# A change to a kernel

A Trainium2 kernel in Tile for eight cores. Each change is traced through the code before it is run; then its result is given, and at the end why.

## The inputs

From the reference program:

~~~python
D_MODEL = 2048
BATCH = 1
SEQ = 256
DEPTH = 2
HEAD_DIM = 128
N_RET_HEADS = D_MODEL // (2 * HEAD_DIM)
N_NA_HEADS = D_MODEL // (2 * HEAD_DIM)
N_DIFF_HEADS = D_MODEL // (2 * HEAD_DIM)
N_X_HEADS = 4
X_HEAD_DIM = 128
N_MEM = 256
GRID_W = 64
NA_WIN_ROWS = 8
NA_WIN_COLS = 16
RET_CHUNK = 128
ATTN_BLOCK = 128
FFN_HIDDEN = -((-8 * D_MODEL) // (3 * 256)) * 256
RMS_EPS = 1e-6
kernel_name = "hybrid_retention_na_diffattn_encoder"
~~~

The reference program's inputs, by name, type and shape, before any split over the cores:

~~~text
x: bfloat16 [1, 256, 2048]
mem: bfloat16 [1, 256, 2048]
norm_mix_g: bfloat16 [2, 2048]
norm_xattn_g: bfloat16 [2, 2048]
norm_mem_g: bfloat16 [2, 2048]
norm_ffn_g: bfloat16 [2, 2048]
w_in_ab: bfloat16 [1, 2048, 7168]
ret_decay_fwd: bfloat16 [1, 8]
ret_decay_bwd: bfloat16 [1, 8]
ret_out_g: bfloat16 [1, 128]
na_q_g: bfloat16 [1, 128]
na_k_g: bfloat16 [1, 128]
na_rpb: bfloat16 [1, 8, 15, 31]
w_out_ab: bfloat16 [1, 2048, 2048]
w_in_c: bfloat16 [1, 2048, 6144]
diff_q_g: bfloat16 [1, 128]
diff_k_g: bfloat16 [1, 128]
lambda_q1: bfloat16 [1, 128]
lambda_k1: bfloat16 [1, 128]
lambda_q2: bfloat16 [1, 128]
lambda_k2: bfloat16 [1, 128]
diff_out_g: bfloat16 [1, 256]
w_out_c: bfloat16 [1, 2048, 2048]
w_xq: bfloat16 [2, 2048, 512]
w_xkv: bfloat16 [2, 2048, 1024]
w_xo: bfloat16 [2, 512, 2048]
xq_g: bfloat16 [2, 128]
xk_g: bfloat16 [2, 128]
w_ffn_in: bfloat16 [2, 2048, 11264]
w_ffn_out: bfloat16 [2, 5632, 2048]
~~~

## The kernel

This version passes the check below. Parts that the changes do not touch are left out, as marked.

~~~python
import math
import numpy as np
import concourse.bass as bass
from concourse import mybir
BF = mybir.dt.bfloat16
F16 = mybir.dt.float16
F32 = mybir.dt.float32
AF = mybir.ActivationFunctionType
OP = mybir.AluOpType
AX = mybir.AxisListType
GROUPS = [list(range(8))]
ALL = ("core_a", "core_b", "hbm")
EPS = 1e-6
D = 2048
SC = 128 ** -0.5
LAM_INIT = 0.8 - 0.6 * math.exp(-0.3)
def input_shard_spec():
    return {
        "na_rpb": (None, ALL, None, None),
        "ret_decay_fwd": (None, ALL),
        "ret_decay_bwd": (None, ALL),
        "w_out_ab": (None, None, ALL),
        "w_out_c": (None, None, ALL),
        "w_xq": (None, None, ("core_a", "core_b")),
        "w_xkv": (None, None, ALL),
        "w_xo": (None, None, ALL),
        "w_ffn_out": (None, None, ALL),
    }
def kernel(tc, ins, outs):
    from contextlib import ExitStack
    nc = tc.nc
    es = ExitStack()
    with es:
        wp = es.enter_context(tc.sbuf_pool(name="wp", bufs=1))
        cp = es.enter_context(tc.sbuf_pool(name="cp", bufs=1))
# ... lines 36 to 43 stand in the diff
        self.parts = parts
    def __getitem__(self, k):
        return self.parts[k[1] // 4][k[0], k[1] % 4, k[2], k[3]]
def _body(tc, nc, ins, outs, wp, cp, ap_, tp, t1p, pa, pt):
    V, S, P, SY, PE = nc.vector, nc.scalar, nc.gpsimd, nc.sync, nc.tensor
    pid_s = SY.partition_id()
    pid_t = PE.partition_id()
    pid_v = V.partition_id()
# ... lines 52 to 58 stand in the diff
                d.ins,
                loads[-depth].ins.name,
                mybir.DependencyInfo(mybir.DependencyClass.Sync, mybir.DependencyReason.DATA),
                reason="pace",
            )
        loads.append(d)
    def acc(n=256):
        return pa.tile([128, n], F32, name="acc")
    def psm(shape, dt=F32):
        return pt.tile(shape, dt, name="psm")
    def tmp(shape, dt, name):
        if shape[-1] == 1 or shape == [128, 2]:
            return tp.tile(shape, dt, name=name)
        return t1p.tile(shape, dt, name=name, tag="t1")
    yb = wp.tile([128, 22528], BF, name="yb", tag="w_fi")
    hbs = [ap_.tile([128, 6144], BF, name=f"hb{t}", tag=f"hall{t}") for t in range(2)]
    bf_view = lambda o, n: yb[:, o:o + n]
    ident_np = np.eye(128, dtype=np.float32)
    j2 = np.zeros((128, 128), np.float32)
    for r in range(2):
        for c in range(64):
            j2[r * 64 + c, r * 64 + 63 - c] = 1.0
# ... lines 81 to 89 left out
    cst = cp.tile([128, 320], F32, name="cst")
    SY.dma_start(out=cst[:], in_=cst_d[:, :])
    xt = yb[:, 0:4096].rearrange("p (t d) -> p t d", t=2)
    for t in range(2):
        SY.dma_start(out=xt[:, t, :], in_=ins["x"][0][t * 128:(t + 1) * 128, :])
    ident = cst[:, 0:128]
    identb = cp.tile([128, 128], BF, name="identb")
    V.tensor_copy(identb[:], ident)
    identh = cp.tile([128, 128], F16, name="identh")
    V.tensor_copy(identh[:], ident)
    maskb = cp.tile([128, 64], BF, name="maskb")
    V.tensor_copy(maskb[:], cst[:, 256:320])
    j2b = cp.tile([128, 128], BF, name="j2b")
    V.tensor_copy(j2b[:], cst[:, 128:256])
    ones = cp.tile([128, 128], F32, name="ones")
    V.memset(ones[:], 1.0)
    ones128 = cp.tile([128, 128], F32, name="ones128")
    V.memset(ones128[:], 1.0 / 128)
    eps = cp.tile([128, 1], F32, name="eps")
    V.memset(eps[:], EPS)
    graw = cp.tile([32, 256], BF, name="graw")
    SY.dma_start(out=graw[0:8, :], in_=ins["norm_mix_g"][0].rearrange("(r c) -> r c", c=256))
    SY.dma_start(out=graw[8:24, :], in_=ins["norm_mem_g"].rearrange("l (r c) -> (l r) c", c=256))
    SY.dma_start(out=graw[24:25, :], in_=ins["norm_mix_g"][1:2, bass.ds(pid_s * 256, 256)])
    SY.dma_start(out=graw[25:27, :], in_=ins["norm_xattn_g"][:, bass.ds(pid_s * 256, 256)])
    SY.dma_start(out=graw[27:29, :], in_=ins["norm_ffn_g"][:, bass.ds(pid_s * 256, 256)])
    gT = cp.tile([128, 2, 32], F32, name="gT")
    for i in range(2):
        g_ps = psm([128, 32], BF)
        PE.transpose(g_ps[:, 0:29], graw[0:29, i::2], identb[0:29, 0:29])
        V.tensor_copy(gT[:, i, 0:29], g_ps[:, 0:29])
    w_ab = wp.tile([128, 8, 2, 7, 128], BF, name="w_ab", tag="w_in")
    w_ab_v = ins["w_in_ab"][0].rearrange("(r p i) (t h c) -> t p r i h c", p=128, i=2, t=7, h=8)
    def load_ab(t):
        for i in range(2):
            wload(w_ab[:, :, i, t, :], w_ab_v[t][:, :, i, bass.ds(pid_s, 1), :].rearrange("p r h c -> p r (h c)"))
    load_ab(5)
    load_ab(4)
    hg = cp.tile([16, 128], BF, name="hg")
    rows = [ins["ret_out_g"], ins["na_q_g"], ins["na_k_g"], ins["diff_q_g"], ins["diff_k_g"], ins["xq_g"], ins["xk_g"]]
    o = 0
    for rr in rows:
        n = rr.shape[0]
        P.dma_start(out=hg[o:o + n, :], in_=rr[:, :])
        o += n
    P.dma_start(out=hg[9:11, :], in_=ins["diff_out_g"][0].rearrange("(e p) -> e p", e=2))
    for k, nm in enumerate(("lambda_q1", "lambda_k1", "lambda_q2", "lambda_k2")):
        P.dma_start(out=hg[11 + k:12 + k, :], in_=ins[nm][:, :])
    traw = cp.tile([128, 2, 4, 64], BF, name="traw")
    for r in range(4):
        P.dma_start(
            out=traw[(r % 2) * 64:(r % 2) * 64 + 64, r // 2, :, :],
            in_=bass.AP(ins["na_rpb"], (7 - r) * 31 + 15 - 63, [[1, 64], [31, 4], [1, 64]]),
        )
    dec = cp.tile([128, 2], BF, name="dec")
    P.dma_start(out=dec[:, 0:1], in_=bass.AP(ins["ret_decay_fwd"], 0, [[0, 128], [1, 1]]))
    P.dma_start(out=dec[:, 1:2], in_=bass.AP(ins["ret_decay_bwd"], 0, [[0, 128], [1, 1]]))
    slope = cp.tile([128, 1], F32, name="slope")
    P.dma_start(out=slope[:], in_=slope_d[bass.ds(pid_p, 1), :, :].rearrange("o p q -> p (o q)"))
    def rstd_cols(ms, tag, nt=2):
        ln = tmp([128, 2], F32, "rs_ln")
        S.activation(ln[:, 0:nt], ms, AF.Ln, bias=eps[:], scale=1.0 / D)
        rc = ap_.tile([128, 2], F32, name="rc_" + tag)
        S.activation(rc[:, 0:nt], ln[:, 0:nt], AF.Exp, scale=-0.5)
        rb = ap_.tile([128, 128 * nt], F32, name="rb_" + tag, tag=f"rb{nt}", bufs=2)
        b_ps = psm([128, 128 * nt])
        for t in range(nt):
            dg = tmp([128, 128], F32, "rs_dg")
            V.tensor_scalar(dg[:], ident, rc[:, t:t + 1], None, OP.mult)
# ... lines 159 to 169 stand in the diff
        S.activation(sq[:], src, AF.Square)
        ss = psm([128, n])
        PE.matmul(ss[:], ones128[:], sq[:], start=True, stop=True)
        r = tmp([128, n], F32, "hn_r%d" % n)
        S.activation(r[:], ss[:], AF.Ln, bias=eps[:])
        S.activation(r[:], r[:], AF.Exp, scale=-0.5)
        V.scalar_tensor_tensor(out, src, gcol, r[:], OP.mult, OP.mult)
    def softmax(src, dt, name, n=128, scale=None):
        nm = tmp([128, 1], F32, "sm_nm")
        V.reduce_max(nm[0:n, :], src, axis=AX.X, negate=True)
        if scale is not None:
            V.tensor_tensor(nm[0:n, :], nm[0:n, :], scale, OP.mult)
        p = tmp([128, 256], dt, name)
        sm = tmp([128, 1], F32, "sm_s")
        kw = {} if scale is None else {"scale": scale}
        S.activation(p[0:n, :], src, AF.Exp, bias=nm[0:n, :], accum_out=sm[0:n, :], **kw)
        ri = tmp([128, 1], F32, "sm_r")
        V.reciprocal(ri[0:n, :], sm[0:n, :])
        return p, ri
    def diag(ri, dt, n=128):
        dg = tmp([128, 128], dt, "sm_dg")
        V.tensor_scalar(dg[0:n, 0:n], cst[0:n, 0:n], ri[0:n, :], None, OP.mult)
        return dg
    def exchange(pairs):
        with tc.collective(replica_groups=GROUPS, shared_outs=[d for d, _, _ in pairs], sems=len(pairs)) as cc:
            incs = []
            for (dst, src, pat), sem in zip(pairs, cc.sems):
                incs.append(cc.remote_dma_broadcast_einops(dst, src, remote_sem=sem, repeat=pat))
            for (dst, src, pat), sem, inc in zip(pairs, cc.sems, incs):
                cc.wait_inc(sem, inc, acquire=[dst])
    def transposed(src, dsts, gidx_list):
        outs_ = []
        dsts = iter(dsts)
        for (gi, split, dt) in gidx_list:
            hi, lo = next(dsts), (next(dsts) if split else None)
            hi, lo = [
                z if z is None or isinstance(z, _Split) else z.bitcast(dt).rearrange("p (r i f) -> p r i f", r=8, i=2)
                for z in (hi, lo)
            ]
            outs_.append((gi, hi, lo))
        for r in range(8):
            for i in range(2):
                ps = psm([128, 256], BF)
                for t in range(2):
# ... lines 214 to 220 stand in the diff
    AI = [(r, i) for r in range(8) for i in range(2)]
    def proj_fm(ps, w_of, xs, sl=slice(None)):
        n = len(AI) * len(xs)
        k = 0
        for (r, i) in AI:
            for x_ in xs:
                PE.matmul(ps, w_of(r, i), x_[:, r, i, sl], start=k == 0, stop=k == n - 1)
                k += 1
    def proj_tm(ps, w_of, xs, t):
        n = len(AI) * len(xs)
        k = 0
        for (r, i) in AI:
            for x_ in xs:
                PE.matmul(ps, x_[:, r, i, t * 128:(t + 1) * 128], w_of(r, i), start=k == 0, stop=k == n - 1)
                k += 1
    xhl = [ap_.tile([128, 4096], BF, name=f"xhl{t}", tag=f"xa{t}") for t in range(2)]
    (xh, xl), = transposed(xt, [xhl[0][:], xhl[1][:]], [(0, True, BF)])
    msx = token_ms(xt, "x0")
    rcx, rbx = rstd_cols(msx[:], "x0")
    hgT = cp.tile([128, 16], F32, name="hgT")
    h_ps = psm([128, 32], BF)
    PE.transpose(h_ps[:, 0:15], hg[0:15, :], identb[0:15, 0:15])
    V.tensor_copy(hgT[:, 0:15], h_ps[:, 0:15])
    G_RET, G_NQ, G_NK, G_DQ, G_DK, G_XQ, G_XK, G_DO = 0, 1, 2, 3, 4, 5, 7, 9
    sgT = cp.tile([128, 16], F32, name="sgT")
    V.tensor_scalar(sgT[:, 0:15], hgT[:, 0:15], SC, None, OP.mult)
    kfT = cp.tile([128, 2], F32, name="kfT")
    V.tensor_tensor(kfT[:], hgT[:, 7:9], sgT[:, 5:7], OP.mult)
    ogT = cp.tile([128, 2], F32, name="ogT")
    V.tensor_scalar(ogT[:], hgT[:, 9:11], 1.0 - LAM_INIT, None, OP.mult)
    load_ab(6)
    mt = yb[:, 8192:12288].rearrange("p (t d) -> p t d", t=2)
    for t in range(2):
        SY.dma_start(out=mt[:, t, :], in_=ins["mem"][0][t * 128:(t + 1) * 128, :])
# ... lines 255 to 257 left out
    SY.dma_start(out=xo_raw, in_=ins["x"][0][:, bass.ds(pid_s * 256, 256)].rearrange("(t p) c -> p t c", p=128))
    w_kv = [wp.tile([128, 8, 2, 128], BF, name=f"w_kv{l}", tag="w_fo", bufs=3) for l in range(2)]
    for l in range(2):
        wload(w_kv[l][:], ins["w_xkv"][l].rearrange("(r p i) c -> p r i c", p=128, i=2))
    w_oab = wp.tile([128, 16, 256], BF, name="w_oab")
    for a in range(0, 16, 8):
        wload(w_oab[:, a:a + 8, :], ins["w_out_ab"][0][a * 128:(a + 8) * 128].rearrange("(a p) c -> p a c", p=128))
    def load_x(l):
        w_xq = wp.tile([128, 8, 2, 128], BF, name=f"w_xq{l}", tag="w_xq")
        w_xo = wp.tile([128, 4, 256], BF, name=f"w_xo{l}", tag="w_xo")
        wload(w_xq[:], ins["w_xq"][l].rearrange("(r p i) c -> p r i c", p=128, i=2))
        wload(w_xo[:], ins["w_xo"][l].rearrange("(h p) c -> p h c", p=128))
        return w_xq, w_xo
    w_x = load_x(0)
    def load_ffn_in(l):
        w = wp.tile([128, 8, 2, 1408], BF, name=f"w_fi{l}", tag="w_fi")
        v = ins["w_ffn_in"][l].rearrange("(r p i) (t h c) -> t p r i h c", p=128, i=2, t=2, h=8)
        for r in range(8):
            gsrc = v[0][:, r, :, bass.ds(pid_s, 1), :].rearrange("p i h c -> p i (h c)")
            usrc = v[1][:, r, :, bass.ds(pid_s, 1), :].rearrange("p i h c -> p i (h c)")
            wload(w[:, r, :, 0:704], gsrc)
            wload(w[:, r, :, 768:1408], usrc[:, :, 0:640])
            wload(w[:, r, :, 704:768], usrc[:, :, 640:704])
        return w
    def load_ffn_out(l):
        ws = []
        for r in range(8):
            if r < 3:
                w = wp.tile([128, 6, 256], BF, name=f"w_fo{l}", tag="w_fo", bufs=3)
            elif r == 7:
                w = ap_.tile([128, 6, 256], BF, name=f"w_fo{l}_{r}", tag="kvm")
            else:
                if r % 2 == 1:
                    w2 = ap_.tile([128, 2, 6, 256], BF, name=f"w_fo{l}_{r}", tag=("oan", "oar")[r // 2 - 1])
                w = w2[:, 1 - r % 2]
            P.memset(w[64:128, 5, :], 0.0)
            wload(w[:, 0:5, :], ins["w_ffn_out"][l][r * 704:r * 704 + 640].rearrange("(c p) n -> p c n", p=128))
            wload(w[0:64, 5, :], ins["w_ffn_out"][l][r * 704 + 640:r * 704 + 704])
            ws.append(w)
        return ws
    w_fi = load_ffn_in(0)
    xres = ap_.tile([128, 2, 256], F32, name="xres0", tag="xres", bufs=2)
    for i in range(2):
        ps = psm([128, 256], BF)
        for t in range(2):
            PE.transpose(ps[:, t * 128:(t + 1) * 128], xo_raw[:, t, i::2], identb[:])
        V.tensor_copy(xres[:, i, :], ps[:])
    def abw(t):
        return lambda r, i: w_ab[:, r, i, t, :]
    def evac_fm(t, name, scale=None):
        ps = acc()
        proj_fm(ps[:], abw(t), (xh, xl))
        q = (tmp if name in ("nk", "nq", "rg") else lambda a, b, c: ap_.tile(a, b, name=c))([128, 256], F32, name)
        if scale is None:
            V.tensor_tensor(q[:], ps[:], rbx[:], OP.mult)
        else:
            V.scalar_tensor_tensor(q[:], ps[:], scale, rbx[:], OP.mult, OP.mult)
        return q
    def evac_tm(t, name):
        ps = acc()
        for kb in range(2):
            proj_tm(ps[:, kb * 128:(kb + 1) * 128], abw(t), (xh, xl), kb)
        v = ap_.tile([128, 2, 128], F32, name=name)
        for kb in range(2):
            S.activation(v[:, kb, :], ps[:, kb * 128:(kb + 1) * 128], AF.Copy, scale=rcx[:, kb:kb + 1])
        return v
    def split_send(dst_hi, dst_lo, src):
        S.activation(dst_hi, src, AF.Copy)
        V.tensor_tensor(dst_lo, src, dst_hi, OP.subtract)
    nk = evac_fm(5, "nk")
    nkn = ap_.tile([128, 256], F32, name="nkn")
    headnorm(nk[:], hgT[:, G_NK:G_NK + 1], nkn[:])
    nq = evac_fm(4, "nq")
    nqn = ap_.tile([128, 256], F32, name="nqn")
    headnorm(nq[:], sgT[:, G_NQ:G_NQ + 1], nqn[:])
    nv = evac_tm(6, "nv")
    dmn = cp.tile([128, 2], F32, name="dmn")
    V.tensor_scalar(dmn[:], dec[:], 0.0, None, OP.min)
    dmx = cp.tile([128, 2], F32, name="dmx")
    V.tensor_scalar(dmx[:], dec[:], 0.0, None, OP.max)
    dab = cp.tile([128, 2], F32, name="dab")
    V.tensor_tensor(dab[:], dmn[:], dmx[:], OP.subtract)
    dex = cp.tile([128, 2], F32, name="dex")
    S.activation(dex[:], dab[:], AF.Exp)
    dln = cp.tile([128, 2], F32, name="dln")
    S.activation(dln[:], dex[:], AF.Ln, bias=ones[:, 0:1])
    lg = cp.tile([128, 2], F32, name="lg")
    V.tensor_tensor(lg[:], dmn[:], dln[:], OP.subtract)
    nlg = cp.tile([128, 2], F32, name="nlg")
    V.tensor_scalar(nlg[:], lg[:], -1.0, None, OP.mult)
    nio = yb[:, 4096:5120].bitcast(F32).rearrange("p (t d) -> p t d", t=2)
    P.iota(nio, [[-128, 2], [1, 256]], base=0, channel_multiplier=-1, allow_small_or_imprecise_dtypes=True)
    de = yb[:, 5120:6144].bitcast(F32).rearrange("p (t d) -> p t d", t=2)
    V.tensor_scalar(de, nio, 0.0, lg[:, 0:1], OP.max, OP.mult)
    de2 = yb[:, 6144:7168].bitcast(F32).rearrange("p (t d) -> p t d", t=2)
    V.tensor_scalar(de2, nio, 0.0, nlg[:, 1:2], OP.min, OP.mult)
    V.tensor_tensor(de, de, de2, OP.add)
    dmat = cp.tile([128, 2, 256], F32, name="dmat")
    S.activation(dmat[:], de, AF.Exp)
    nslope = cp.tile([128, 1], F32, name="nslope")
    V.tensor_scalar(nslope[:], slope[:], -1.0, None, OP.mult)
# ... lines 359 to 367 stand in the diff
    for h in range(2):
        lp = psm([128, 4, 64])
        PE.matmul(lp[:], j2b[:], traw[:, h, :, :], start=True, stop=False)
        PE.matmul(lp[:], identb[:], maskb[:].unsqueeze(1).to_broadcast([128, 4, 64]), start=False, stop=False)
        PE.matmul(lp[:], nqn[:, h * 128:(h + 1) * 128], nkn[:], start=False, stop=True)
        p_, ri = softmax(lp[:].rearrange("p a b -> p (a b)"), F32, "na_p")
        dg = diag(ri, F32)
        tps = psm([128, 2, 128])
        for kb in range(2):
            PE.matmul(tps[:, kb, :], p_[:, kb * 128:(kb + 1) * 128], dg[:], start=True, stop=True)
        pts = tmp([128, 2, 128], F32, "na_pt")
        V.tensor_copy(pts[:], tps[:])
        on_ps = psm([128, 128])
        for kb in range(2):
            PE.matmul(on_ps[:], nv[:, kb, :], pts[:, kb, :], start=kb == 0, stop=kb == 1)
        split_send(osn[:, h, 0, :], osn[:, h, 1, :], on_ps[:])
        exchange([(oan[:, h], osn[:, h], "R p l f -> S p R l f")])
    rk = evac_fm(1, "rk", SC)
    rq = evac_fm(0, "rq")
    am = ap_.tile([128, 2, 256], F32, name="am")
    for kb in range(2):
        sp = psm([128, 256])
        PE.matmul(sp[:], rk[:, kb * 128:(kb + 1) * 128], rq[:], start=True, stop=True)
        V.tensor_tensor(am[:, kb, :], sp[:], dmat[:, kb, :], OP.mult)
    rg = evac_fm(3, "rg")
    ge = ap_.tile([128, 256], F32, name="ge")
    S.activation(ge[:], rg[:], AF.Exp, scale=-1.0)
    V.tensor_scalar(ge[:], ge[:], 1e30, None, OP.min)
    S.activation(ge[:], ge[:], AF.Ln, bias=ones[:, 0:1])
    S.activation(ge[:], ge[:], AF.Exp, scale=-1.0)
    V.scalar_tensor_tensor(ge[:], ge[:], hgT[:, G_RET:G_RET + 1], rg[:], OP.mult, OP.mult)
    rv = evac_tm(2, "rv")
    osr = ap_.tile([128, 2, 2, 128], F16, name="osr")
    oar = ap_.tile([128, 2, 8, 2, 128], F16, name="oar", tag="oar")
    for h in range(2):
        hs = slice(h * 128, (h + 1) * 128)
        or_ps = psm([128, 128])
        for kb in range(2):
            PE.matmul(or_ps[:], rv[:, kb, :], am[:, kb, hs], start=kb == 0, stop=kb == 1)
        sq = tmp([128, 128], F32, "r_sq")
        S.activation(sq[:], or_ps[:], AF.Square)
        og = tmp([128, 128], F32, "r_og")
        V.tensor_tensor(og[:], or_ps[:], ge[:, hs], OP.mult)
        ss = psm([128, 128])
        PE.matmul(ss[:], ones128[:], sq[:], start=True, stop=True)
        r = tmp([128, 128], F32, "r_r")
        S.activation(r[:], ss[:], AF.Ln, bias=eps[:])
        S.activation(r[:], r[:], AF.Exp, scale=-0.5)
        V.tensor_tensor(og[:], og[:], r[:], OP.mult)
        split_send(osr[:, h, 0, :], osr[:, h, 1, :], og[:])
        exchange([(oar[:, h], osr[:, h], "R p l f -> S p R l f")])
    kvs = [tmp([128, 256], (F32, F16)[l], f"kvs{l}") for l in range(2)]
    for l, xs in ((0, (mh0, ml0)), (1, (mh1,))):
        ps = acc()
        proj_fm(ps[:], lambda r, i: w_kv[l][:, r, i, :], xs)
        V.tensor_tensor(kvs[l][:], ps[:], rbm[:], OP.mult)
    kva = [
        ap_.tile([128, 8, 256], F32, name="kva0", tag="hall1"),
# ... lines 426 to 433 stand in the diff
            V.tensor_copy(z[:, q_, :], kva[l][:, bass.ds(pid_v // 2 + 4 * q_, 1), :].rearrange("p o f -> p (o f)"))
        kn = ap_.tile([128, 256], dt, name=f"xkn{l}")
        headnorm(z[:, 0, :], kfT[:, l:l + 1], kn[:])
        xk.append(kn)
        vps = psm([128, 2, 128], dt)
        for kb in range(2):
            PE.transpose(vps[:, kb, :], z[:, 1, kb * 128:(kb + 1) * 128], ident if l == 0 else identh[:])
        vv = ap_.tile([128, 2, 128], dt, name=f"xvv{l}")
# ... lines 442 to 473 stand in the diff
        sa = ap_.tile([128, 8, 1], F32, name="sa" + tag)
        exchange([
# ... lines 476 to 486 stand in the diff
        qps = psm([128, 64])
        tok = bass.ds((pid_t % 2) * 64, 64)
        k = 0
        for (r, i) in AI:
# ... lines 491 to 519 stand in the diff
        os_ = ap_.tile([128, nl, 64], F16, name=f"xos{tag}{t}", tag="xos", bufs=2)
        if split:
            split_send(os_[:, 0, :], os_[:, 1, :], ops[:])
        else:
# ... lines 524 to 541 stand in the diff
                ps = acc(128)
                lin(ps[:], 640)
                V.tensor_tensor(gu[0:64, 0, :], ps[0:64, :], rb[0:64, :], OP.mult)
                S.activation(gu[0:64, 1, :], ps[64:128, :], AF.Copy)
                V.tensor_tensor(gu[0:64, 1, :], gu[0:64, 1, :], rb[0:64, :], OP.mult)
            else:
                n = 128
                ps = pa.tile([128, 2, 128], F32, name="acc")
                lin(ps[:, 0, :], c * 128)
                lin(ps[:, 1, :], 768 + c * 128)
                V.tensor_tensor(gu[:], ps[:], rb[:].unsqueeze(1).to_broadcast([128, 2, 128]), OP.mult)
            sg = tmp([128, 128], F32, "f_s")
            S.activation(sg[0:n, :], gu[0:n, 0, :], AF.Exp, scale=-1.0)
            V.tensor_tensor(gu[0:n, 1, :], gu[0:n, 1, :], gu[0:n, 0, :], OP.mult)
# ... lines 556 to 582 stand in the diff
        for r in range(0, 8, 4):
            for i in range(2):
                wload(
                    w_c[:, r:r + 4, i, t * 256:(t + 1) * 256],
# ... lines 587 to 606 stand in the diff
    l_ps = psm([128, 2])
    PE.matmul(l_ps[:], ones[:], lpr[:], start=True, stop=True)
    lex = cp.tile([128, 2], F32, name="lex")
    S.activation(lex[:], l_ps[:], AF.Exp)
# ... lines 611 to 643 stand in the diff
            PE.matmul(lp[:], identb[:], ali[:, h, :], start=True, stop=False)
            PE.matmul(lp[:], dq[:, c, TS[h]], dk[:, c, :], start=False, stop=True)
            p_, ri = softmax(lp[:], F16, f"d_p{c}")
            if c == 1:
# ... lines 648 to 665 stand in the diff
        dr = tmp([128, 128], F32, "dr")
        S.activation(dr[:], ss[:], AF.Ln, bias=eps[:], scale=0.5)
        S.activation(dr[:], dr[:], AF.Exp, scale=-0.5)
# ... lines 669 to 685 stand in the diff
            tps = psm([128, 128])
# ... lines 687 to 698 stand in the diff
~~~

## The check

Each version is built for the chip and then run in the instruction-level simulator with its race detector on. The run must end, and the outputs must be finite and agree with the reference within bounds. A version can fail by a data race, a semaphore race, a deadlock, NaN or inf, wrong values, a read of memory that it has not written, or a refusal by the build. The simulator fills memory that was never written with NaN and refuses most reads of bytes that still belong to an earlier tile. Tile gives a tile its slot at its first write; tiles of one tag take their slots in the order in which the code first writes them, while other ready work may be reordered; a deadlock over slots is found when the kernel is built.

## Change 1, to the kernel above

~~~diff
--- before.py
+++ after.py
@@ -36,8 +36,8 @@
         ap_ = es.enter_context(tc.sbuf_pool(name="ap", bufs=1))
         tp = es.enter_context(tc.sbuf_pool(name="tp", bufs=2))
         t1p = es.enter_context(tc.sbuf_pool(name="t1p", bufs=9))
-        pa = es.enter_context(tc.psum_pool(name="pa", bufs=4))
-        pt = es.enter_context(tc.psum_pool(name="pt", bufs=4))
+        pa = es.enter_context(tc.psum_pool(name="pa", bufs=3))
+        pt = es.enter_context(tc.psum_pool(name="pt", bufs=5))
         _body(tc, nc, ins, outs, wp, cp, ap_, tp, t1p, pa, pt)
 class _Split:
     def __init__(self, parts):
@@ -52,7 +52,7 @@
     pid_p = P.partition_id()
     S.preload_act_table_set("natural_log_exp_and_others")
     loads = []
-    def wload(out, in_, depth=4):
+    def wload(out, in_, depth=3):
         d = SY.dma_start(out=out, in_=in_)
         if len(loads) >= depth:
             tc.add_manual_dep(
@@ -159,11 +159,18 @@
             PE.matmul(b_ps[:, t * 128:(t + 1) * 128], ones[:], dg[:], start=True, stop=True)
         V.tensor_copy(rb[:], b_ps[:])
         return rc, rb
+    last_copy = [None]
     def token_ms(src, tag):
         ms = ap_.tile([128, 2], F32, name="ms_" + tag)
         for t in range(2):
             jk = yb[:, 20480:22528]
-            S.activation(jk, src[:, t, :], AF.Square, accum_out=ms[:, t:t + 1])
+            a = S.activation(jk, src[:, t, :], AF.Square, accum_out=ms[:, t:t + 1])
+            tc.add_manual_dep(
+                a.ins,
+                last_copy[0].ins.name,
+                mybir.DependencyInfo(mybir.DependencyClass.NoSync, mybir.DependencyReason.DATA),
+                reason="order",
+            )
         return ms
     def headnorm(src, gcol, out, n=256):
         sq = tmp([128, n], F32, "hn_sq%d" % n)
@@ -214,7 +221,7 @@
                     PE.transpose(ps[:, t * 128:(t + 1) * 128], src[:, t, r * 256 + i:(r + 1) * 256:2], identb[:])
                 for gi, hi, lo in outs_:
                     g = gT[:, i, gi + r:gi + r + 1]
-                    S.activation(hi[:, r, i, :], ps[:], AF.Copy, scale=g)
+                    last_copy[0] = S.activation(hi[:, r, i, :], ps[:], AF.Copy, scale=g)
                     if lo is not None:
                         V.scalar_tensor_tensor(lo[:, r, i, :], ps[:], g, hi[:, r, i, :], OP.mult, OP.subtract)
         return [(hi, lo) for _, hi, lo in outs_]
@@ -359,9 +366,9 @@
     ali = cp.tile([128, 2, 256], BF, name="ali")
     V.tensor_scalar(de2, nio, nslope[:], None, OP.mult)
     V.scalar_tensor_tensor(ali[:], nio, slope[:], de2, OP.mult, OP.min)
-    msm = token_ms(mt, "m")
     hb2 = _Split([z[:, 4096:6144].bitcast(F16).rearrange("p (r i f) -> p r i f", r=4, i=2) for z in hbs])
     (mh0, ml0), (mh1, _) = transposed(mt, [hbs[0][:, 0:4096], hbs[1][:, 0:4096], hb2], [(8, True, BF), (16, False, F16)])
+    msm = token_ms(mt, "m")
     rcm, rbm = rstd_cols(msm[:], "m")
     osn = ap_.tile([128, 2, 2, 128], F16, name="osn")
     oan = ap_.tile([128, 2, 8, 2, 128], F16, name="oan", tag="oan")
@@ -426,8 +433,7 @@
         ap_.tile([128, 8, 256], F16, name="kva1", tag="hall0"),
     ]
     exchange([(kva[l][:], kvs[l][:], "R p f -> S p R f") for l in range(2)])
-    xk, xv = [], []
-    for l in range(2):
+    def kv_prep(l):
         dt = F32 if l == 0 else F16
         z = ap_.tile([128, 2, 256], dt, name=f"kvm{l}", tag="kvm")
         for q_ in range(2):
@@ -442,32 +448,40 @@
         V.tensor_copy(vv[:], vps[:])
         xv.append(vv)
     TS = [slice(0, 128), slice(128, 256)]
+    def run(gens):
+        res = [None] * len(gens)
+        live = list(enumerate(gens))
+        while live:
+            nxt = []
+            for k, g in live:
+                try:
+                    next(g)
+                    nxt.append((k, g))
+                except StopIteration as e:
+                    res[k] = e.value
+            live = nxt
+        return res
     def resid(t, xres):
-        pss = [acc(128), acc(128)]
-        for i in range(2):
-            PE.matmul(pss[i][:], ident, xres[:, i, TS[t]], start=True, stop=False)
-        return pss
+        ps = pa.tile([128, 2, 128], F32, name="acc")
+        PE.matmul(ps[:], ident, xres[:, :, TS[t]], start=True, stop=False)
+        return ps
     def new_x(tag):
         return ap_.tile([128, 2, 256], F32, name="xres" + tag, tag="xres", bufs=2)
-    def post(t, pss, xn, gidx, split, tag):
+    def post(t, ps, xn, gidx, split, tag, want):
         tag = f"{tag}{t}"
         nl = 2 if split else 1
         xs = ap_.tile([128, 2, nl, 128], F16, name="xs" + tag, tag="xs", bufs=2)
-        sq = [tmp([128, 128], F32, "post_sq") for _ in range(2)]
-        for i in range(2):
-            g = gT[:, i, gidx:gidx + 1]
-            if i == 0:
-                S.activation(xs[:, i, 0, :], pss[i][:], AF.Copy, scale=g)
-            else:
-                V.tensor_scalar(xs[:, i, 0, :], pss[i][:], g, None, OP.mult)
-            if split:
-                V.scalar_tensor_tensor(xs[:, i, 1, :], pss[i][:], g, xs[:, i, 0, :], OP.mult, OP.subtract)
-        for i in range(2):
-            S.activation(sq[i][:], pss[i][:], AF.Square)
-            V.tensor_copy(xn[:, i, TS[t]], pss[i][:])
+        g = [gT[:, i, gidx:gidx + 1] for i in range(2)]
+        S.activation(xs[:, 0, 0, :], ps[:, 0, :], AF.Copy, scale=g[0])
+        V.tensor_scalar(xs[:, 1, 0, :], ps[:, 1, :], g[1], None, OP.mult)
+        if split:
+            for i in (1, 0):
+                V.scalar_tensor_tensor(xs[:, i, 1, :], ps[:, i, :], g[i], xs[:, i, 0, :], OP.mult, OP.subtract)
+        sq = tmp([128, 2, 128], F32, "post_sq")
+        S.activation(sq[:], ps[:], AF.Square)
         s_ps = psm([128, 1])
         for i in range(2):
-            PE.matmul(s_ps[:], sq[i][:], ones[:, 0:1], start=i == 0, stop=i == 1)
+            PE.matmul(s_ps[:], sq[:, i, :], ones[:, 0:1], start=i == 0, stop=i == 1)
         ss = ap_.tile([128, 1], F32, name="ss" + tag)
         V.tensor_copy(ss[:], s_ps[:])
         xa = ap_.tile([128, 8, 2, nl, 128], F16, name="xa" + tag, tag=f"xa{t}")
@@ -476,11 +490,31 @@
             (xa[:].rearrange("p r i l f -> p r (i l f)"), xs[:].rearrange("p i l f -> p (i l f)"), "R p f -> S p R f"),
             (sa[:], ss[:], "R p f -> S p R f"),
         ])
+        S.activation(xn[:, :, TS[t]], ps[:], AF.Copy)
+        yield
         ms = ap_.tile([128, 1], F32, name="ms" + tag)
         V.reduce_sum(ms[:], sa[:].rearrange("p r o -> p (r o)"), axis=AX.X)
-        rc, rb = rstd_cols(ms[:], tag, 1)
-        return xa, rc, rb
-    def xattn(l, t, xa, rb, xres, xn, gidx, tag, w_x):
+        if want == "b":
+            dg = tmp([128, 128], F32, "rs_dg")
+            V.tensor_scalar(dg[:], ident, ms[:], None, OP.mult)
+            b_ps = psm([128, 128])
+            PE.matmul(b_ps[:], ones[:], dg[:], start=True, stop=True)
+            rb = ap_.tile([128, 128], F32, name="rb_" + tag, tag="rb1", bufs=2)
+            S.activation(rb[:], b_ps[:], AF.Ln, bias=eps[:], scale=1.0 / D)
+            S.activation(rb[:], rb[:], AF.Exp, scale=-0.5)
+            return xa, rb
+        v = ap_.tile([128, 1], F32, name="v" + tag)
+        V.tensor_scalar(v[:], ms[:], EPS / D, EPS * EPS, OP.mult, OP.add)
+        if want == "v":
+            return xa, v
+        ln = tmp([128, 1], F32, "rs_ln")
+        S.activation(ln[:], ms[:], AF.Ln, bias=eps[:], scale=1.0 / D)
+        rc = ap_.tile([128, 1], F32, name="rc" + tag)
+        S.activation(rc[:], ln[:], AF.Exp, scale=-0.5)
+        dgv = ap_.tile([128, 128], F32, name="dgv" + tag, tag="rb1", bufs=2)
+        V.tensor_scalar(dgv[:], ident, v[:], None, OP.mult)
+        return xa, rc, dgv
+    def xattn(l, t, xa, v, xres, xn, gidx, tag, w_x):
         split = l == 0
         dt = F32 if split else F16
         nl = 2 if split else 1
@@ -491,29 +525,30 @@
             for h in range(nl):
                 PE.matmul(qps[:], w_x[0][:, r, i, :], xa[:, r, i, h, tok], start=k == 0, stop=k == 16 * nl - 1)
                 k += 1
-        q = tmp([128, 64], F32, "x_q")
-        V.tensor_tensor(q[:], qps[:], rb[:, bass.ds((pid_v % 2) * 64, 64)], OP.mult)
-        if dt != F32:
-            qd = tmp([128, 64], dt, "x_qd")
-            S.activation(qd[:], q[:], AF.Copy)
-        else:
-            qd = q
+        yield
+        sq = tmp([128, 64], F32, "x_sq")
+        S.activation(sq[:], qps[:], AF.Square)
+        q = tmp([128, 64], dt, f"x_q{l}")
+        V.tensor_copy(q[:], qps[:])
+        yield
+        ssp = psm([64, 1])
+        PE.matmul(ssp[:], sq[:], ones128[:, 0:1], start=True, stop=False)
+        PE.matmul(ssp[:], sel[:], v[:], start=False, stop=True)
         lp = psm([64, 256])
-        PE.matmul(lp[:], qd[:], xk[l][:], start=True, stop=True)
-        sq = tmp([128, 64], F32, "x_sq")
-        S.activation(sq[:], q[:], AF.Square)
-        ssp = psm([64, 1])
-        PE.matmul(ssp[:], sq[:], ones128[:, 0:1], start=True, stop=True)
+        PE.matmul(lp[:], q[:], xk[l][:], start=True, stop=True)
+        yield
         rq_ = tmp([128, 1], F32, "x_r")
-        S.activation(rq_[0:64, :], ssp[:], AF.Ln, bias=eps[0:64, :])
+        S.activation(rq_[0:64, :], ssp[:], AF.Ln)
         S.activation(rq_[0:64, :], rq_[0:64, :], AF.Exp, scale=-0.5)
         p_, ri = softmax(lp[:], dt, f"x_p{l}", 64, rq_[0:64, :])
         dg = diag(ri, dt, 64)
+        yield
         tps = psm([128, 2, 64])
         for kb in range(2):
             PE.matmul(tps[:, kb, :], p_[0:64, kb * 128:(kb + 1) * 128], dg[0:64, 0:64], start=True, stop=True)
         ptt = tmp([128, 2, 64], dt, f"x_pt{l}")
         V.tensor_copy(ptt[:], tps[:])
+        yield
         ops = psm([128, 64])
         for kb in range(2):
             PE.matmul(ops[:], xv[l][:, kb, :], ptt[:, kb, :], start=kb == 0, stop=kb == 1)
@@ -524,18 +559,22 @@
             S.activation(os_[:, 0, :], ops[:], AF.Copy)
         oa = ap_.tile([128, 8, nl, 64], F16, name=f"xoa{tag}{t}", tag=f"xoa{t}")
         exchange([(oa[:], os_[:], "R p l f -> S p R l f")])
-        pss = resid(t, xres)
+        yield
+        ps = resid(t, xres)
         for i in range(2):
             for k, (h, z) in enumerate([(h, z) for h in range(4) for z in range(nl)]):
-                PE.matmul(pss[i][:], w_x[1][:, h, i::2], oa[:, 2 * h:2 * h + 2, z, :], start=False, stop=k == 4 * nl - 1)
-        return post(t, pss, xn, gidx, False, tag)
+                PE.matmul(ps[:, i, :], w_x[1][:, h, i::2], oa[:, 2 * h:2 * h + 2, z, :], start=False, stop=k == 4 * nl - 1)
+        yield
+        return (yield from post(t, ps, xn, gidx, False, tag, "b"))
+    CORD = (5, 0, 1, 2, 3, 4)
     def ffn_in(l, t, xa, rb, w_fi):
-        hid = ap_.tile([128, 6, 128], F16, name=f"hid{l}{t}", tag=f"hid{t}")
-        P.memset(hid[64:128, 5, :], 0.0)
+        hid = ap_.tile([128, 2, 3, 128], F16, name=f"hid{l}{t}", tag=f"hid{t}")
+        P.memset(hid[64:128, 0, 0, :], 0.0)
+        ha = ap_.tile([128, 2, 8, 3, 128], F16, name=f"hall{l}{t}", tag=f"hall{t}")
         def lin(ps, c0):
             for k, (r, i) in enumerate(AI):
                 PE.matmul(ps, w_fi[:, r, i, c0:c0 + 128], xa[:, r, i, 0, :], start=k == 0, stop=k == 15)
-        for c in (5, 0, 1, 2, 3, 4):
+        for pos, c in enumerate(CORD):
             gu = tmp([128, 2, 128], F32, "f_gu")
             if c == 5:
                 n = 64
@@ -556,27 +595,37 @@
             V.tensor_scalar(sg[0:n, :], sg[0:n, :], 1e30, None, OP.min)
             S.activation(sg[0:n, :], sg[0:n, :], AF.Ln, bias=ones[0:n, 0:1])
             S.activation(sg[0:n, :], sg[0:n, :], AF.Exp, scale=-1.0)
-            V.tensor_tensor(hid[0:n, c, :], sg[0:n, :], gu[0:n, 1, :], OP.mult)
-        ha = ap_.tile([128, 8, 6, 128], F16, name=f"hall{l}{t}", tag=f"hall{t}")
-        exchange([(ha[:].rearrange("p r c f -> p r (c f)"), hid[:].rearrange("p c f -> p (c f)"), "R p f -> S p R f")])
+            V.tensor_tensor(hid[0:n, pos // 3, pos % 3, :], sg[0:n, :], gu[0:n, 1, :], OP.mult)
+            if pos % 3 == 2:
+                gr = pos // 3
+                exchange([(
+                    ha[:, gr].rearrange("p r c f -> p r (c f)"),
+                    hid[:, gr].rearrange("p c f -> p (c f)"),
+                    "R p f -> S p R f",
+                )])
         return ha
+    HORD = [(gr, r, k) for gr in range(2) for r in range(8) for k in range(3)]
+    sel = cp.tile([128, 64], F32, name="sel")
+    V.tensor_copy(sel[:], cst[:, bass.ds((pid_v % 2) * 64, 64)])
     x1, x2 = new_x("a0"), new_x("b0")
-    st = []
+    pst = []
     for t in range(2):
-        pss = resid(t, xres)
-        for i in range(2):
-            k = 0
-            for base, oa in ((8, oan), (0, oar)):
-                for h in range(8):
-                    for z in range(2):
-                        PE.matmul(pss[i][:], w_oab[:, base + h, i::2], oa[:, t, h, z, :], start=False, stop=k == 31)
-                        k += 1
-        st.append(post(t, pss, x1, 25, True, "a0"))
+        ps = resid(t, xres)
+        for base, oa in ((8, oan), (0, oar)):
+            for h in range(8):
+                for z in range(2):
+                    for i in range(2):
+                        PE.matmul(ps[:, i, :], w_oab[:, base + h, i::2], oa[:, t, h, z, :], start=False, stop=base + h + z == 8)
+        pst.append(ps)
+    st = run([post(t, pst[t], x1, 25, True, "a0", "v") for t in range(2)])
+    xk, xv = [], []
+    kv_prep(0)
     w_fo = load_ffn_out(0)
-    st = [xattn(0, t, st[t][0], st[t][2], x1, x2, 27, "b0", w_x) for t in range(2)]
+    st = run([xattn(0, t, *st[t], x1, x2, 27, "b0", w_x) for t in range(2)])
+    kv_prep(1)
     xres = x2
     w_x = load_x(1)
-    has = [ffn_in(0, t, st[t][0], st[t][2], w_fi) for t in range(2)]
+    has = [ffn_in(0, t, *st[t], w_fi) for t in range(2)]
     w_c = wp.tile([128, 8, 2, 768], BF, name="w_c", tag="w_in")
     wcv = ins["w_in_c"][0].rearrange("(r p i) (t h c) -> t p r i h c", p=128, i=2, t=3, h=8)
     for t in (1, 0, 2):
@@ -587,20 +636,43 @@
                     wcv[t][:, r:r + 4, i, bass.ds(pid_s, 1), :].rearrange("p r h c -> p r (h c)"),
                 )
     w_oc = wp.tile([128, 16, 256], BF, name="w_oc", tag="w_oab")
-    for a in range(0, 16, 8):
-        wload(w_oc[:, a:a + 8, :], ins["w_out_c"][0][a * 128:(a + 8) * 128].rearrange("(a p) c -> p a c", p=128))
+    for a in range(0, 16, 4):
+        wload(w_oc[:, a:a + 4, :], ins["w_out_c"][0][a * 128:(a + 4) * 128].rearrange("(a p) c -> p a c", p=128))
     w_fi = load_ffn_in(1)
     x3 = new_x("c0")
-    st = []
+    pst = []
     for t in range(2):
-        pss = resid(t, xres)
-        for i in range(2):
-            for r in range(8):
-                for c in range(6):
-                    PE.matmul(pss[i][:], w_fo[r][:, c, i::2], has[t][:, r, c, :], start=False, stop=r + c == 12)
-        st.append(post(t, pss, x3, 24, False, "c0"))
+        ps = resid(t, xres)
+        for n, (gr, r, k) in enumerate(HORD):
+            for i in range(2):
+                PE.matmul(ps[:, i, :], w_fo[r][:, CORD[gr * 3 + k], i::2], has[t][:, gr, r, k, :], start=False, stop=n == 47)
+        pst.append(ps)
+    st = run([post(t, pst[t], x3, 24, False, "c0", "m") for t in range(2)])
     xres = x3
     w_fo = load_ffn_out(1)
+    dq = ap_.tile([128, 2, 256], F16, name="dq", tag="nkn")
+    dk = ap_.tile([128, 2, 256], F16, name="dk", tag="nqn")
+    dv = ap_.tile([128, 2, 256], F16, name="dv", tag="nv")
+    for t in range(2):
+        xa, rc, dgv = st[t]
+        for c0, dst, gcol in ((256, dk, hgT[:, G_DK:G_DK + 1]), (0, dq, sgT[:, G_DQ:G_DQ + 1])):
+            ps = pa.tile([128, 2, 128], F32, name="acc")
+            for c in range(2):
+                for k, (r, i) in enumerate(AI):
+                    PE.matmul(ps[:, c, :], w_c[:, r, i, c0 + c * 128:c0 + (c + 1) * 128], xa[:, r, i, 0, :], start=k == 0, stop=k == 15)
+            sq = tmp([128, 2, 128], F32, "d_sq")
+            S.activation(sq[:], ps[:], AF.Square)
+            ss = psm([128, 2, 128])
+            PE.matmul(ss[:], ones[:], dgv[:].unsqueeze(1).to_broadcast([128, 2, 128]), start=True, stop=False)
+            PE.matmul(ss[:], ones128[:], sq[:], start=False, stop=True)
+            r_ = tmp([128, 2, 128], F32, "d_r")
+            S.activation(r_[:], ss[:], AF.Ln)
+            S.activation(r_[:], r_[:], AF.Exp, scale=-0.5)
+            V.scalar_tensor_tensor(dst[:, :, TS[t]], ps[:], gcol, r_[:], OP.mult, OP.mult)
+        ps = acc()
+        for k, (r, i) in enumerate(AI):
+            PE.matmul(ps[:], xa[:, r, i, 0, :], w_c[:, r, i, 512:768], start=k == 0, stop=k == 15)
+        S.activation(dv[:, t, :], ps[:], AF.Copy, scale=rc[:])
     lpr = cp.tile([128, 2], F32, name="lpr")
     V.tensor_tensor(lpr[:, 0:1], hgT[:, 11:12], hgT[:, 12:13], OP.mult)
     V.tensor_tensor(lpr[:, 1:2], hgT[:, 13:14], hgT[:, 14:15], OP.mult)
@@ -611,33 +683,9 @@
     nlam = cp.tile([128, 1], F32, name="nlam")
     V.tensor_tensor(nlam[:], lex[:, 1:2], lex[:, 0:1], OP.subtract)
     V.tensor_scalar(nlam[:], nlam[:], -LAM_INIT, None, OP.add)
-    dq = ap_.tile([128, 2, 256], F16, name="dq", tag="nkn")
-    dk = ap_.tile([128, 2, 256], F16, name="dk", tag="nqn")
-    dv = ap_.tile([128, 2, 256], F16, name="dv", tag="nv")
-    for t in range(2):
-        xa, rc, rb = st[t]
-        for c0, dst, gcol in ((256, dk, hgT[:, G_DK:G_DK + 1]), (0, dq, sgT[:, G_DQ:G_DQ + 1])):
-            ps = pa.tile([128, 2, 128], F32, name="acc")
-            for c in range(2):
-                for k, (r, i) in enumerate(AI):
-                    PE.matmul(ps[:, c, :], w_c[:, r, i, c0 + c * 128:c0 + (c + 1) * 128], xa[:, r, i, 0, :], start=k == 0, stop=k == 15)
-            q = tmp([128, 2, 128], F32, "d_q")
-            V.tensor_tensor(q[:], ps[:], rb[:].unsqueeze(1).to_broadcast([128, 2, 128]), OP.mult)
-            sq = tmp([128, 2, 128], F32, "d_sq")
-            S.activation(sq[:], q[:], AF.Square)
-            ss = psm([128, 2, 128])
-            PE.matmul(ss[:], ones128[:], sq[:], start=True, stop=True)
-            r_ = tmp([128, 2, 128], F32, "d_r")
-            S.activation(r_[:], ss[:], AF.Ln, bias=eps[:])
-            S.activation(r_[:], r_[:], AF.Exp, scale=-0.5)
-            V.scalar_tensor_tensor(dst[:, :, TS[t]], q[:], gcol, r_[:], OP.mult, OP.mult)
-        ps = acc()
-        for k, (r, i) in enumerate(AI):
-            PE.matmul(ps[:], xa[:, r, i, 0, :], w_c[:, r, i, 512:768], start=k == 0, stop=k == 15)
-        S.activation(dv[:, t, :], ps[:], AF.Copy, scale=rc[:, 0:1])
     osd = ap_.tile([128, 2, 2, 128], F16, name="osd", tag="osn")
     oad = ap_.tile([128, 2, 8, 2, 128], F16, name="oad", tag="hall0")
-    for h in range(2):
+    def diff_attn(h):
         ps_, dgs = [], []
         for c in range(2):
             lp = psm([128, 256])
@@ -648,18 +696,21 @@
                 V.tensor_tensor(ri[:], ri[:], nlam[:], OP.mult)
             ps_.append(p_)
             dgs.append(diag(ri, F16))
+        yield
         tps = psm([128, 2, 128])
         for kb in range(2):
             for c in range(2):
                 PE.matmul(tps[:, kb, :], ps_[c][:, kb * 128:(kb + 1) * 128], dgs[c][:], start=c == 0, stop=c == 1)
         ptd = tmp([128, 2, 128], F16, "d_pt")
         V.tensor_copy(ptd[:], tps[:])
+        yield
         po = psm([128, 2, 128])
         for e in range(2):
             for kb in range(2):
                 PE.matmul(po[:, e, :], dv[:, kb, e * 128:(e + 1) * 128], ptd[:, kb, :], start=kb == 0, stop=kb == 1)
         osq = tmp([128, 2, 128], F32, "d_osq")
         S.activation(osq[:], po[:], AF.Square)
+        yield
         ss = psm([128, 128])
         for e in range(2):
             PE.matmul(ss[:], ones128[:], osq[:, e, :], start=e == 0, stop=e == 1)
@@ -669,17 +720,19 @@
         for e in range(2):
             V.scalar_tensor_tensor(osd[:, h, e, :], po[:, e, :], ogT[:, e:e + 1], dr[:], OP.mult, OP.mult)
         exchange([(oad[:, h], osd[:, h], "R p l f -> S p R l f")])
+    run([diff_attn(h) for h in range(2)])
     x4, x5 = new_x("a1"), new_x("b1")
-    st = []
+    pst = []
     for t in range(2):
-        pss = resid(t, xres)
-        for i in range(2):
-            for h in range(8):
-                for e in range(2):
-                    PE.matmul(pss[i][:], w_oc[:, 2 * h + e, i::2], oad[:, t, h, e, :], start=False, stop=h + e == 8)
-        st.append(post(t, pss, x4, 26, False, "a1"))
-    st = [xattn(1, t, st[t][0], st[t][2], x4, x5, 28, "b1", w_x) for t in range(2)]
-    has = [ffn_in(1, t, st[t][0], st[t][2], w_fi) for t in range(2)]
+        ps = resid(t, xres)
+        for h in range(8):
+            for e in range(2):
+                for i in range(2):
+                    PE.matmul(ps[:, i, :], w_oc[:, 2 * h + e, i::2], oad[:, t, h, e, :], start=False, stop=h + e == 8)
+        pst.append(ps)
+    st = run([post(t, pst[t], x4, 26, False, "a1", "v") for t in range(2)])
+    st = run([xattn(1, t, *st[t], x4, x5, 28, "b1", w_x) for t in range(2)])
+    has = [ffn_in(1, t, *st[t], w_fi) for t in range(2)]
     xtm = ap_.tile([128, 2, 256], F32, name="xtm", tag="am")
     for t in range(2):
         for i in range(2):
@@ -687,12 +740,16 @@
             PE.transpose(tps[:], x5[:, i, TS[t]], ident)
             V.tensor_copy(xtm[:, t, i::2], tps[:])
     for t in range(2):
-        ps = acc()
-        for r in range(8):
-            for c in range(6):
-                PE.matmul(ps[:], has[t][:, r, c, :], w_fo[r][:, c, :], start=r + c == 0, stop=r + c == 12)
-        yo = ap_.tile([128, 256], BF, name=f"yo{t}", tag="xs", bufs=2)
-        V.tensor_tensor(yo[:], ps[:], xtm[:, t, :], OP.add)
-        ya = ap_.tile([128, 8, 256], BF, name=f"ya{t}", tag=f"xa{t}")
-        exchange([(ya[:], yo[:], "R p f -> S p R f")])
-        SY.dma_start(out=outs[0][0][TS[t], :], in_=ya[:].rearrange("p r f -> p (r f)"))
+        nh = t + 1
+        w = 256 // nh
+        ya = ap_.tile([128, nh, 8, w], BF, name=f"ya{t}", tag=f"xa{t}")
+        for hf in range(nh):
+            cs_ = slice(hf * w, (hf + 1) * w)
+            ps = acc(w)
+            for n, (gr, r, k) in enumerate(HORD):
+                PE.matmul(ps[:], has[t][:, gr, r, k, :], w_fo[r][:, CORD[gr * 3 + k], cs_], start=n == 0, stop=n == 47)
+            yo = ap_.tile([128, w], BF, name=f"yo{t}{hf}", tag="xs", bufs=2)
+            V.tensor_tensor(yo[:], ps[:], xtm[:, t, cs_], OP.add)
+            exchange([(ya[:, hf], yo[:], "R p f -> S p R f")])
+            dst = outs[0][0][TS[t], :].rearrange("t (r h c) -> t h r c", r=8, h=nh)[:, hf]
+            SY.dma_start(out=dst, in_=ya[:, hf])
~~~

### Trace

1. The hunks in order.
 - Pools: `pa` goes from 4 to 3 and `pt` from 4 to 5 PSUM banks.
 - `wload`: pacing depth goes from 4 to 3.
 - `token_ms`: a NoSync edge from each Square to `last_copy[0]`, which `transposed` sets. `token_ms(mt)` moves after `transposed(mt, ...)`.
 - The kv loop becomes `kv_prep(l)`, touching `z` (tag `kvm`), `kva[l]` (tags `hall1`, `hall0`), `xk` and `xv`.
 - `run` drives generators. `resid` uses one [128,2,128] accumulator. `post` yields and has the forms "b", "v" and "m".
 - `xattn`: unnormalised q, with `sel` and `v` added into `ssp`; yields between stages.
 - `ffn_in`: `hid` and `ha` split into two groups of three, with two exchanges.
 - Main body: `sel`, `pst`, `kv_prep(0)`, `load_ffn_out(0)`, xattn 0, `kv_prep(1)`, ffn 0; then `w_oc` loads, `HORD` order, and dq/dk/dv with `dgv`.
 - `diff_attn` becomes a generator. The last layer writes the output in one piece for t=0 and two for t=1.

2. PSUM total: 3 + 5 = 8 banks, the number the Trainium skill (PSUM page) gives per partition. [128,2,128] F32 is 1024 bytes, inside one 2 KiB bank. Two `pst` tiles live together need two of three `pa` slots, and nothing else takes `acc` between them and the end of `post`.

3. `resid` accumulation. `PE.matmul(ps[:], ident, xres[:, :, TS[t]], start=True, stop=False)` writes 256 columns, so bits are set in both halves. The later `ps[:, i, :]` matmuls use `start=False`, so both halves add. Does `stop=base + h + z == 8` end the group early? First trip base=8, h=0, z=0 gives 8, so stop is True there; last trip base=0, h=7, z=1 also gives 8. The PSUM page states that `last_mm` has no observable effect and the bits stay set, so the sums continue. That closes for the values.

4. `token_ms` edge: is `last_copy[0]` None at the first call? `transposed(xt, ...)` runs before `msx = token_ms(xt, "x0")`, and `transposed(mt, ...)` before the second. Set both times, and the edge points back to an earlier Scalar instruction.

5. `diff_attn` slots, `pt` with 5: lp for h=0 takes 0 and 1, lp for h=1 takes 2 and 3, tps0 takes 4. tps1 reuses 0 after the softmax of lp(0,0). po0 takes 1, po1 takes 2, ss0 takes 3, ss1 takes 4, each after its previous reader. The `t1` tag has 9: p and dg for two h and two c make 8, ptd0 is the ninth, and ptd1 takes the place of a p freed by tps0's matmuls. No cycle.

6. `xattn` math: q unnormalised is q_raw; the true q is q_raw·rstd. The score factor becomes 1/sqrt(mean(q_raw²) + eps·(ms/D + eps)). `v = ms*EPS/D + EPS*EPS` is that second term, and `sel` picks the 64 token columns of the identity. The formula agrees. `sel` is written before the first `xattn`.

7. `xres`, bufs=2: xres0, x1, x2, x3, x4, x5. x2's first write needs xres0 released, which follows both `resid` calls of a0. x3 needs x1, released after the b0 `resid`. These go round without waiting on themselves.

8. `kvm` tag, in `ap_` with bufs=1. Who writes it, in code order? `kv_prep(0)` writes `z = ap_.tile(..., name=f"kvm{l}", tag="kvm")`. Then `w_fo = load_ffn_out(0)` reaches r=7: `w = ap_.tile([128, 6, 256], BF, ..., tag="kvm")`, first written by `P.memset(w[64:128, 5, :], 0.0)`. Then `kv_prep(1)` writes kvm1 by `V.tensor_copy(z[:, q_, :], kva[l][...])`. The order is kvm0, w_fo0_7, kvm1. Before the change both kvm tiles came ahead of `load_ffn_out(0)`.

9. When does w_fo0_7 let go of the slot? Its last readers are the c0 matmuls, `PE.matmul(ps[:, i, :], w_fo[r][:, CORD[gr * 3 + k], i::2], has[t][:, gr, r, k, :], ...)` with r=7, for t=0 and t=1. So kvm1 waits for those. Is that only a late `kv_prep(1)`, whose xk[1] and xv[1] are first needed in layer 1?

10. Those matmuls read `has[0]`, which is `ha = ap_.tile([128, 2, 8, 3, 128], F16, name=f"hall{l}{t}", tag=f"hall{t}")`, tag `hall0` for t=0. The earlier holder of `hall0` is `ap_.tile([128, 8, 256], F16, name="kva1", tag="hall0")`. hall00 is first written by the exchange inside `ffn_in`, and needs kva1 released.

11. kva1's readers are the two `V.tensor_copy(z[:, q_, :], kva[l][...])` of `kv_prep(1)`, at l=1. They write kvm1. The chain closes:
 - copy of kva1 into kvm1 waits for w_fo0_7's release;
 - w_fo0_7's release waits for the r=7 c0 matmuls;
 - those wait for hall00 to be filled;
 - hall00 waits for kva1's release;
 - kva1's release waits for the copy of kva1 into kvm1.

12. Can reordering break the ring? Tiles of one tag get first writes in code order, so kvm1 cannot go ahead of w_fo0_7, nor hall00 ahead of kva1. Each tag has one slot, from the pool's `bufs=1` and no override on these tiles. The remaining links are true data reads. For t=1, `hall1` held kva0, read by `kv_prep(0)` ahead of the load; only the t=0 side is caught, and one ring suffices.

13. Remaining places. `hid` rows 64 to 127 of group 0, position 0 are zeroed by `P.memset(hid[64:128, 0, 0, :], 0.0)`, and `CORD[0]` is 5, so the half chunk matches. `rb1` with two slots holds two rb and then two dgv, after ffn 0 has read rb. The final pieces, w=256 and then 128, match `(r h c)`. Nothing there is met earlier.

14. Weighing: the arithmetic and PSUM changes close, while the ring over `kvm` and `hall0` holds on every schedule and needs no input values. The forecast is a slot deadlock found as the kernel is built, before any numbers exist.

Verdict before the run: it deadlocks (chance of passing: 3 in 100).

### Result

The version deadlocked.

~~~text
concourse.bass_interp.DeadlockException: Deadlock detected!
Tile hid10_2925 (needed by I-2926, InstMemset from kernel.py::572) is waiting for a slot of tag 'hid0' of pool 'ap' (bufs=1); all of that tag's slots are held by hid00_1478.
Tile hid11_3174 (needed by I-3175, InstMemset from kernel.py::572) is waiting for a slot of tag 'hid1' of pool 'ap' (bufs=1); all of that tag's slots are held by hid01_1727.
Tile w_fo1_2274 (needed by I-2275, InstMemset from kernel.py::300) is waiting for a slot of tag 'w_fo' of pool 'wp' (bufs=3); all of that tag's slots are held by w_fo0_1193, w_fo0_1197, w_fo0_1201.
Tile w_fo1_3_2286 (needed by I-2287, InstMemset from kernel.py::300) is waiting for a slot of tag 'oan' of pool 'ap' (bufs=1); all of that tag's slots are held by w_fo0_3_1205.
Tile w_fo1_5_2293 (needed by I-2294, InstMemset from kernel.py::300) is waiting for a slot of tag 'oar' of pool 'ap' (bufs=1); all of that tag's slots are held by w_fo0_5_1212.
Tile kvm1_1457 (needed by I-1458, InstTensorCopy from kernel.py::440) is waiting for a slot of tag 'kvm' of pool 'ap' (bufs=1); all of that tag's slots are held by w_fo0_7_1219.
Tile w_fi1_1994 (needed by I-1995, InstDMACopy from kernel.py::56) is waiting for a slot of tag 'w_fi' of pool 'wp' (bufs=1); all of that tag's slots are held by w_fi0_318.
Tile acc_1598 (needed by I-1599, InstMatmult from kernel.py::576) is waiting for a slot of tag 'acc' (without tag= or offset=, a tile's tag is its name) of pool 'pa' (bufs=3); all of that tag's slots are held by acc_1482, acc_1510, acc_1552.
Tile hall00_1480 (needed by I-1593, InstRemoteDMABroadcastHostgenTriggerAnt from kernel.py::201) is waiting for a slot of tag 'hall0' of pool 'ap' (bufs=1); all of that tag's slots are held by kva1_983.
If the tiles on a line above must be live at the same time, raise bufs= for their tag or give some of them another tag.
[cut]
~~~

## Trying a fix

Steps 8 to 11 found it. The message shows kvm1_1457 waiting for 'kvm', held by w_fo0_7_1219, and hall00_1480 waiting for 'hall0', held by kva1_983. `kv_prep(1)` must precede `load_ffn_out(0)`, which keeps the weight load early.

~~~diff
--- before.py
+++ after.py
@@ -621,7 +621,7 @@
     xk, xv = [], []
     kv_prep(0)
+    kv_prep(1)
     w_fo = load_ffn_out(0)
     st = run([xattn(0, t, *st[t], x1, x2, 27, "b0", w_x) for t in range(2)])
-    kv_prep(1)
     xres = x2
     w_x = load_x(1)
~~~

The `kvm` order becomes kvm0, kvm1, w_fo0_7. Both copies of kva1 need only the finished exchange and kvm0's release, so `hall0` is free before `ffn_in`. No tile is added: SBUF stays as it was and PSUM stays at 3 + 5 banks. Remaining risks are a second ring over `t1` or the three `acc` slots in the interleaved stages, or wrong numbers in the new normalisation. The trace's counts make these unlikely. Chance of passing: 86 in 100.

The patched version stopped with an error in the simulator.

~~~text
concourse.bass_interp.WorkerFailure: Worker process crashed during simulation: 2 (exit code 1), 3 (exit code 1), 4 (exit code 1), 8 (exit code 1)
Worker 2 raised RuntimeError: I-997: start=False matmul into acc_994 outside an open accumulation group in that PSUM bank (none started, already stopped, or the data belongs to another group): missing start=True?
(The other workers' errors are in this exception's `raised`, and on stderr.)
~~~

### A second try, on top of the first

The first fault is gone: the build passed, and a second that it hid now shows. I-997 is a `start=False` matmul into acc_994. Counting from the tile, I-995 is the `ident` matmul of `resid`, which opens one group over both halves. I-996 is base=8, h=0, z=0, i=0, and I-997 the same with i=1. `stop=base + h + z == 8` is already true at I-996, which closes the group for the bank although it wrote only half 0. The change set this off by merging two tiles into one and using that condition. Only the last matmul of both halves may stop. The loops in `xattn`, over `HORD` and over `w_oc` would also stop at i=0 ahead of a matmul at i=1, so all four are mended. Separate starts would lose the residual's single group.

~~~diff
--- before.py
+++ after.py
@@ -564,5 +564,5 @@
         for i in range(2):
             for k, (h, z) in enumerate([(h, z) for h in range(4) for z in range(nl)]):
-                PE.matmul(ps[:, i, :], w_x[1][:, h, i::2], oa[:, 2 * h:2 * h + 2, z, :], start=False, stop=k == 4 * nl - 1)
+                PE.matmul(ps[:, i, :], w_x[1][:, h, i::2], oa[:, 2 * h:2 * h + 2, z, :], start=False, stop=i == 1 and k == 4 * nl - 1)
         yield
         return (yield from post(t, ps, xn, gidx, False, tag, "b"))
@@ -616,5 +616,5 @@
                 for z in range(2):
                     for i in range(2):
-                        PE.matmul(ps[:, i, :], w_oab[:, base + h, i::2], oa[:, t, h, z, :], start=False, stop=base + h + z == 8)
+                        PE.matmul(ps[:, i, :], w_oab[:, base + h, i::2], oa[:, t, h, z, :], start=False, stop=base == 0 and h + z + i == 9)
         pst.append(ps)
     st = run([post(t, pst[t], x1, 25, True, "a0", "v") for t in range(2)])
@@ -646,5 +646,5 @@
         for n, (gr, r, k) in enumerate(HORD):
             for i in range(2):
-                PE.matmul(ps[:, i, :], w_fo[r][:, CORD[gr * 3 + k], i::2], has[t][:, gr, r, k, :], start=False, stop=n == 47)
+                PE.matmul(ps[:, i, :], w_fo[r][:, CORD[gr * 3 + k], i::2], has[t][:, gr, r, k, :], start=False, stop=n + i == 48)
         pst.append(ps)
     st = run([post(t, pst[t], x3, 24, False, "c0", "m") for t in range(2)])
@@ -729,5 +729,5 @@
             for e in range(2):
                 for i in range(2):
-                    PE.matmul(ps[:, i, :], w_oc[:, 2 * h + e, i::2], oad[:, t, h, e, :], start=False, stop=h + e == 8)
+                    PE.matmul(ps[:, i, :], w_oc[:, 2 * h + e, i::2], oad[:, t, h, e, :], start=False, stop=h + e + i == 9)
         pst.append(ps)
     st = run([post(t, pst[t], x4, 26, False, "a1", "v") for t in range(2)])
~~~

Each of the four accumulations now has one start over 256 columns and one stop, on its last matmul: h=7, z=1, i=1; i=1 with the last k; n=47, i=1; h=7, e=1, i=1. No tile, order or operand changes, so the slot result should stand. The risk is a check that wants a stop on each half, against which I-997's own columns speak, and faults later in the run that neither try has reached. Chance of passing: 83 in 100.

The patched version passed the check.

The run confirms that the ring is gone and that no later fault stops the check; nothing ran on a chip. For the check the patch cures both faults. The move of `kv_prep(1)` takes away the deadlock, while the four `stop=` hunks only satisfy the checker: on trn2 the stop flag has no observable effect, so they change no value there. It gives up placing `kv_prep(1)` behind the layer-0 `xattn`. No run tested the four `stop=` hunks one by one. "`kv_prep(1)` must precede `load_ffn_out(0)`" is too strong: scratch under a tag of its own, if SBUF has room for it, would also open the ring.

## Why change 1 failed

The rule that tiles of one tag are first written in code order decides the ring: `kvm` has one slot, and before the change the kv loop wrote both its tiles ahead of the load.

A second path, likely from the code, runs through tag `t1`. `headnorm` on kvm1 first writes its `sq` there ahead of every `f_gu` of `ffn_in`. While the copy into kvm1 waits, no `gu` can be written, which fits the accumulators still held. Writing kvm1 before the load opens this path too.

The second fault has its own rule, which the simulator's message states: here, a `start=False` matmul needs an open accumulation group in its PSUM bank. A stop on one half closes it for the other half as well. Before the change each `i` had its own accumulator, so its stop ended nothing else. In the `w_oab` loop the condition is wrong apart from the merge: `base + h + z == 8` already holds on the first trip, so even an accumulator for each `i` would have been stopped before its second `w_oab` matmul. The old `k == 31` held only on the last. On trn2 the Trainium skill (PSUM page) gives the stop flag no observable effect, so this objection is the checker's.

On a chip. The build stops while the instructions are being ordered, so no program exists and nothing reaches a chip.

The trace in hindsight. The forecast was right about the deadlock. Steps 8 to 11 decided it. Step 12 is false in "only the t=0 side is caught": the `headnorm` of `kv_prep(1)` also has its first write of a `t1` tile ahead of every `f_gu`, for t=0 and t=1.

Step 3 recounts correctly, with 8 + 0 + 0 and 0 + 7 + 1 as the only sums of 8, and its claim about values on the chip rests on the PSUM page. As a forecast of the check it fell short: the simulator refuses the `start=False` matmul after the stop here. Step 14's "the arithmetic and PSUM changes close" is therefore false for the check. The first build stopped before it could show this.

The counts of 3 + 5 banks and nine `t1` tiles hold. The patched version ran to its end, so the normalisation and the split output are borne out by the simulator.

To carry over. When a block that must release a tile is moved past a load sharing a tag with its scratch, list the new first-write order of every tag that the block writes and follow the load's last reader back to what the moved block must release. When two accumulators are merged into one group with one start over both halves, put the one stop on the last matmul of the whole group, and check that its condition holds on no earlier trip. Halves that each run from their own start to their own stop, one after the other, need no such change.
